# A change to a kernel

A Trainium2 kernel in raw Bass. Each change is traced through the code before it is run; then its result is given, and at the end why.

## The inputs

From the reference program:

~~~python
D_MODEL = 1024
BATCH = 1
SEQ = 128
DEPTH = 1
DEC_BATCH = 1
DEC_SEQ = 1024
PAST_LEN = 128
GRID_W = 64
D_MIX = D_MODEL
D_POOL = D_MIX // 2
POOL_WINDOWS = (2, 4, 8, 16)
POOL_GROUP = D_POOL // len(POOL_WINDOWS)
D_SSM = D_MIX - D_POOL
SSM_P = 16
SSM_G = D_SSM // SSM_P
SSM_N = 64
D_FF = 4 * D_MODEL
EPS = 1e-6
kernel_name = "hybrid_pool_s5_dit_prefix_step"
F32 = jnp.float32
_drawn_inputs = setup_inputs
def setup_inputs(seed: int = 0) -> dict:
    key = jax.random.key(seed)
    ks = iter(jax.random.split(key, 40))
    def nrm(shape, scale):
        return jax.random.normal(next(ks), shape, F32) * scale
    n_idx = jnp.arange(SSM_N, dtype=F32)
    return {
        "x_prompt": nrm((BATCH, SEQ, D_MODEL), 1.0),
        "x_sample": nrm((DEC_BATCH, DEC_SEQ, D_MODEL), 1.0),
        "state_ssm": nrm((DEC_BATCH, DEPTH, 2, SSM_G, SSM_N, 2), 0.3),
        "c": nrm((DEC_BATCH, D_MODEL), 1.0),
        "c_ctx": nrm((D_MODEL,), 1.0),
        "norm_mix": 1.0 + nrm((DEPTH, D_MODEL), 0.02),
        "norm_mlp": 1.0 + nrm((DEPTH, D_MODEL), 0.02),
        "w_ada": nrm((DEPTH, D_MODEL, 6 * D_MODEL), 0.5 * D_MODEL ** -0.5),
        "b_ada": nrm((DEPTH, 6 * D_MODEL), 0.02),
        "w_in": nrm((DEPTH, D_MODEL, D_MIX), D_MODEL ** -0.5),
        "w_out": nrm((DEPTH, D_MIX, D_MODEL), D_MIX ** -0.5),
        "pool_w": nrm((DEPTH, len(POOL_WINDOWS), POOL_GROUP, POOL_GROUP), POOL_GROUP ** -0.5),
        "pool_scale": 1.0 + nrm((DEPTH, D_POOL), 0.1),
        "ssm_a_re": -0.5 + nrm((DEPTH, 2, SSM_G, SSM_N), 0.01),
        "ssm_a_im": math.pi * n_idx + nrm((DEPTH, 2, SSM_G, SSM_N), 0.01),
        "ssm_log_dt": jax.random.uniform(next(ks), (DEPTH, 2, SSM_G), F32,
                                         math.log(1e-3), math.log(1e-1)),
        "ssm_b_re": nrm((DEPTH, 2, SSM_G, SSM_N, SSM_P), (0.5 / SSM_P) ** 0.5),
        "ssm_b_im": nrm((DEPTH, 2, SSM_G, SSM_N, SSM_P), (0.5 / SSM_P) ** 0.5),
        "ssm_c_re": nrm((DEPTH, 2, SSM_G, SSM_P, SSM_N), (0.5 / SSM_N) ** 0.5),
        "ssm_c_im": nrm((DEPTH, 2, SSM_G, SSM_P, SSM_N), (0.5 / SSM_N) ** 0.5),
        "ssm_d": nrm((DEPTH, SSM_G, SSM_P), 1.0),
        "ssm_w_glu": nrm((DEPTH, D_SSM, D_SSM), D_SSM ** -0.5),
        "w_mlp1": nrm((DEPTH, D_MODEL, D_FF), D_MODEL ** -0.5),
        "w_mlp2": nrm((DEPTH, D_FF, D_MODEL), D_FF ** -0.5),
        "norm_out": 1.0 + nrm((D_MODEL,), 0.02),
    }
def setup_inputs(seed=0):
    import zlib
    import numpy as np
    out = dict(_drawn_inputs(seed))
    spreads = {}
    factors = {'state_ssm': 4.738,
     'norm_mix': 3.119,
     'norm_mlp': 6.582,
     'pool_scale': 2.874,
     'ssm_a_re': 4.353,
     'ssm_c_re': 5.579,
     'ssm_c_im': 5.411,
     'norm_out': 2.856}
    for name, (base, spread) in spreads.items():
        noise = np.random.default_rng([zlib.crc32(name.encode()), seed]).standard_normal(out[name].shape)
        drawn = base * np.exp(spread * noise) if base else spread * noise
        out[name] = __import__('jax').numpy.asarray(drawn.astype(out[name].dtype))
    for name, factor in factors.items():
        out[name] = (out[name] * factor).astype(out[name].dtype)
    return out
~~~

## The kernel

This version passes the check below. Parts that the changes do not touch are left out, as marked.

~~~python
import concourse.bass as bass
from concourse import mybir
F32 = mybir.dt.float32
F32R = mybir.dt.float32r
ALU = mybir.AluOpType
ACT = mybir.ActivationFunctionType
P = 128
D = 1024
KB = D // P
LAT, CTX = 1024, 128
T = LAT + CTX
TT = T // P
TG = 384
NG = T // TG
L = 8
CL, CC = LAT // L, CTX // L
CH = CL + CC
NR, NK = 16, CH // 16
KL = CL // 16
G, N, SP = 32, 64, 16
Q = 2 * G
DFF = 4 * D
FC = 256
NFC = DFF // FC
ROWS, GW = 16, 64
EPS = 1e-6
MAGIC = 1.5 * 2.0 ** 23
TWO_PI = (6.28125, 1.93500518798828125e-3, 3.0199159819e-7)
PITCH = GW + 8
PADDED = 31 * PITCH + 8
FLAT_CTX = ROWS * PITCH + 8
FLAT = FLAT_CTX + CTX + 8
# ... lines 33 to 48 stand in the diff
          ssm_w_glu, w_mlp1, w_mlp2, norm_out, inv_count, y_prompt, y_sample, new_state):
    V, S, PE, GP = nc.vector, nc.scalar, nc.tensor, nc.gpsimd
    def at(name, shape, offset, dt=F32):
        return nc.alloc_sbuf_tensor_at(name, list(shape), dt, offset=offset)
    R_X, R_W, R_RAW, R_A, R_U, R_P, R_S, R_C = (RESERVED + k * 512 for k in (0, 144, 208, 240, 304, 340, 376, 395))
    XH = at("x_hi", [P, KB, T], R_X, F32R)
    XL = at("x_lo", [P, KB, T], R_X + 36 * KBYTE, F32R)
    WH = [at(f"w_hi{i}", [P, 1024], R_W + i * 8 * KBYTE, F32R) for i in range(4)]
    WL = [at(f"w_lo{i}", [P, 1024], R_W + i * 8 * KBYTE + 4 * KBYTE, F32R) for i in range(4)]
    RAW = [at(f"raw{i}", [P, 1024], R_RAW + i * 4 * KBYTE) for i in range(4)]
    XS = [at(f"x_tile{i}", [P, D], R_W + 4 * i * KBYTE if i < 6 else R_A + 4 * (i - 1) * KBYTE) for i in range(TT)]
    SQ0 = at("square_dump0", [P, D], R_A + 16 * KBYTE)
# ... lines 61 to 67 stand in the diff
    def tiny(name, shape):
        n = 4
        for x in shape[1:]:
            n *= x
        small[0] += (n + 31) // 32 * 32
        return at(name, shape, small[0] - (n + 31) // 32 * 32)
    LDT, DT = tiny("log_dt", [P, Q]), tiny("dt", [P, Q])
    AR, AI, EX, TH, KT, RT = (tiny(n, [P, Q]) for n in ("a_re", "a_im", "growth", "angle", "turns", "rest"))
    SR, SH, C0, NUM, DEN, RD = (tiny(n, [P, Q]) for n in ("sine", "half_sine", "cosine", "nom", "den", "rden"))
    M1, M2, M3, M4 = (tiny(f"m{i}", [P, Q]) for i in range(4))
    ZR, ZS, ZT, ZU = (tiny(n, [P, Q]) for n in ("z_re", "z_im_signed", "z_re_signed", "z_im_neg"))
    ZI = tiny("z_im", [P, Q])
    SGN = tiny("sign", [P, 1])
    TB = tiny("b_tmp", [P, Q, SP])
    PT = [tiny(f"pow_tmp{i}", [P, 4, Q]) for i in range(2)]
    assert small[0] <= R_P
    B1 = at("b_bar", [P, Q, SP], R_C)
    PR = at("pow_re", [P, L + 1, Q], R_C + 4096)
    PI = at("pow_im", [P, L + 1, Q], R_C + 6400)
    ID = at("identity", [P, P], R_C + 8704)
    AQ = at("a8_im_signed", [P, Q], R_C + 9216)
    ADA = [at(f"ada_cols{i}", [P, 2, KB], R_C + 9728 + 64 * i) for i in range(4)]
    COL = at("vector_cols", [P, 36], R_C + 9984)
    CONST = at("constants", [P, 4], R_C + 10144)
    EPSB, CSG, ONE = CONST[:, 0:1], CONST[:, 1:2], CONST[0:1, 2:4]
# ... lines 93 to 96 left out
    WB = [at("to_state_a", [P, 2, GB, P], R_A), at("to_state_b", [P, 2, GB, P], R_W + 16 * KBYTE)]
    U = [at(f"u_chunks{i}", [P, GB, CH], R_U + i * 9216) for i in range(2)]
    H = [at("states_a", [P, G, NR, NK], R_P), at("states_b", [P, G, NR, NK], R_X + 18 * KBYTE)]
    E = [at("block_sums_a", [P, G, NK], R_S + 7680), at("block_sums_b", [P, G, NK], R_X + 72448)]
    FIN = at("ctx_final", [P, Q], R_C + 9472)
    CA = [at("from_state_a", [P, 2, GB, P], R_X), at("from_state_b", [P, 2, GB, P], R_W)]
    LOC = [at("local_a", [P, GB, P], R_X + 36 * KBYTE), at("local_b", [P, GB, P], R_X + 54 * KBYTE)]
    KKA = at("kernels_a", [SP, GB, 15, SP], R_W + 16 * KBYTE)
    KK = [[KKA[:, 0:8], KKA[:, 8:16]],
          [at(f"kernels_b{h}", [SP, 8, 15, SP], o)[:] for h, o in enumerate((R_X + 62 * KBYTE, R_X + 44 * KBYTE))]]
    Y = [at(f"y_chunks{i}", [P, GB, CH], R_U + i * 9216) for i in range(2)]
    C1 = at("c_signed", [P, Q, SP], R_A + 6 * KBYTE)
    C2 = at("c_turned", [P, Q, SP], R_A + 10 * KBYTE)
    TPQ = at("fold_pq", [P, 1152], R_S)
# ... lines 111 to 113 left out
    DD = at("d_diag", [SP, G, SP], R_S + 7680)
    ROW2 = [at("ada_row2_0", [2, 512], R_X + 16 * KBYTE)[0:2, :], at("ada_row2_1", [34, 512], R_S + 7680)[32:34, :]]
    POOL = at("pool_in", [P, 4, T], R_A + 14336)
    PB = [at(f"sums{i}", [P, PADDED], R_X + 8960 * i) for i in range(2)]
    RZ = at("column_sums", [P, PADDED], R_X + 36 * KBYTE)
    PAD0 = at("padded", [P, FLAT], R_X + 36 * KBYTE + 8960)
    CTXB = at("ctx_sums", [P, CTX], R_X + 36 * KBYTE + 14144)
    PWS = at("pool_w_sb", [P, 4, P], R_X + 36 * KBYTE + 15872)
    INV = at("inv_count_b", [P, T], R_S + 4608)
    ACC = at("acc", [P, TT, D], R_U)
    YR = at("y_rows", [P, 4, T], R_U)
    YH = at("y_hi", [P, 4, TG], R_A, F32R)
    YL = at("y_lo", [P, 4, TG], R_A + 6 * KBYTE, F32R)
# ... lines 127 to 129 left out
    GBT = at("gate_b", [P, 2, D], R_C)
    GLUW = [(at(f"glu_w_hi{i}", [P, 1024], R_P + 8 * i * KBYTE, F32R), at(f"glu_w_lo{i}", [P, 1024], R_P + (8 * i + 4) * KBYTE, F32R))
            for i in range(2)]
    POOLW = [(at(f"pool_w_hi{i}", [P, 1024], R_A + 8 * i * KBYTE, F32R), at(f"pool_w_lo{i}", [P, 1024], R_A + (8 * i + 4) * KBYTE, F32R))
             for i in range(4)]
    FH = at("f_hi", [P, 2, T], R_A, F32R)
    FL = at("f_lo", [P, 2, T], R_A + 9 * KBYTE, F32R)
    RL = [at(f"relu{i}", [P, TG], R_A + 18 * KBYTE + 1536 * i) for i in range(2)]
    FT = [at(f"f_tmp{i}", [P, TG], R_A + 21 * KBYTE + 1536 * i) for i in range(2)]
    BT = [at(f"gated{i}", [P, 512], R_A + 24 * KBYTE + 2048 * i) for i in range(4)]
    W2G = [at(f"w2_gated{i}", [P, D], R_A + (24 + 4 * i) * KBYTE) for i in range(2)]
    XN = [at(f"xn_tile{i}", [P, D], R_W + (16 + 4 * i) * KBYTE) for i in range(2)]
    HT1 = [at(f"h1_tile{i}", [P, KB, P], R_W + (24 + 4 * i) * KBYTE) for i in range(2)]
    NO = at("norm_out_b", [P, D], R_S + 4608)
    SQ = at("square_dump", [P, D], R_S)
    XT = [at("x_again0", [P, D], R_S + 4608), at("x_again1", [P, D], R_S)]
    BANK = [nc.alloc_psum_tensor(f"bank{i}", [P, 512], F32) for i in range(8)]
# ... lines 147 to 149 left out
    GD = scratch("gates", (2, 2, D))
    names = ["raw0", "raw1", "raw2", "raw3", "ada_used", "w_hi", "w_split", "mm_act", "mm_dve", "ev_act",
             "ev_dve", "vec_in", "dtab_in", "b_in", "bias0_in", "xt0", "xt1", "xt2", "xt3", "xt4", "xt5", "xt6", "xt7", "xt8", "id_ready", "id_zero", "sgn_ready",
             "dve", "powers", "chain", "silu_done", "ada_mm", "row_ready", "ada_cols",
# ... lines 154 to 169 left out
    N_ADA0, N_IN, N_ADA2, N_HALF, N_GLU = 16, 8, 2 * (KB + 1), 4, 2
    FIRST_IN = N_ADA0
    FIRST_ADA2 = FIRST_IN + N_IN
# ... lines 173 to 178 left out
    PARTS = [1, 0, 2, 3, 4, 5]
# ... lines 180 to 199 left out
    def y_split(g):
        if g == NG - 1:
            return YH[:], YL[:]
        cols = slice((g + 1) * TG, (g + 2) * TG)
        return XH[:, 4:KB, cols], XL[:, 4:KB, cols]
    def turn_banks(t):
        return (BANK[4], BANK[5]) if t % 2 == 0 else (BANK[6], BANK[7])
# ... lines 207 to 237 left out
    def wb_bank(k):
        n = WB_ORDER.index(k)
        return BANK[4 + n % 4] if n < 8 else BANK[5 + (n - 8) % 3]
    @block.sync
    def _(sp):
        def free(n):
# ... lines 244 to 246 left out
            if m < FIRST_IN:
                sp.wait_ge(s.ada_used, m + 1)
            elif m < FIRST_ADA2:
                sp.wait_ge(s.w_split, m - FIRST_IN + 1)
# ... lines 251 to 257 left out
        def load_ada(n, part, k):
            load(n, RAW[n % 4][:], ada_v[:, k, part * D:(part + 1) * D])
        def load_ada_unit(u):
            n = FIRST_ADA2 + u
            part, k = 2 + u // (KB + 1), u % (KB + 1)
            if k < KB:
                load_ada(n, part, k)
            else:
                load(n, RAW[n % 4][0:1, :], b_ada[:, part * D:(part + 1) * D])
        def load_in(i):
            n = FIRST_IN + i
            load(n, RAW[n % 4][:].rearrange("p (k f) -> p k f", k=KB), in_v[:, :, IN_MB[i] * P:(IN_MB[i] + 1) * P])
# ... lines 270 to 274 left out
        for i in range(N_ADA0):
            load_ada(i, PARTS[i // KB], i % KB)
# ... lines 277 to 286 left out
        def load_rows(first, row0, i):
            n = first + i
            load(n, RAW[n % 4][:], w_out[0, (row0 + i) * P:(row0 + i + 1) * P, :])
# ... lines 290 to 307 left out
        for i in range(N_GLU):
            n = FIRST_GLU + i
            load(n, RAW[n % 4][:].rearrange("p (k f) -> p k f", k=2), glu_v[:, 2 * i:2 * i + 2, :])
# ... lines 311 to 330 left out
        def load_mlp(i, f0, col):
            n = FIRST_MLP + i
            if i < 2:
                dst, src = RAW[n % 4][:].rearrange("p (k f) -> p k f", k=4), w1_v[:, 4 * i:4 * i + 4, col]
            else:
                dst, src = RAW[n % 4][:], w_mlp2[0, f0, :]
# ... lines 337 to 355 left out
    def _(gp):
        GP.memset(ID[:], 0.0).then_inc(s.id_zero, 1)
        gp.wait_ge(s.id_zero, 1)
        GP.affine_select(out=ID[:], in_=ID[:], compare_op=ALU.not_equal, fill=1.0, base=0, pattern=[[-1, P]],
                         channel_multiplier=1).then_inc(s.id_ready, 1)
        gp.wait_ge(s.id_ready, 1)
# ... lines 362 to 365 left out
        GP.memset(ONE[:], 1.0).then_inc(s.sgn_ready, 1)
# ... lines 367 to 400 left out
        def skip_weights():
# ... lines 402 to 404 left out
            GP.tensor_tensor(DD[:], DD[:], ID[0:SP, 0:SP].unsqueeze(1).to_broadcast([SP, G, SP]), ALU.mult).then_inc(s.dd_ready, 1)
# ... lines 406 to 480 left out
    def _(act):
# ... lines 482 to 485 left out
        for k in range(2):
            part = PARTS[k]
            act.dma_start(BIAS0[:, k * D:(k + 1) * D], b_ada[:, part * D:(part + 1) * D]).then_inc(s.bias0_in, 16)
# ... lines 489 to 501 left out
        def stats(t, src, dump, base):
            S.activation(dump, src, ACT.Square, accum_out=STAT[0][:, t:t + 1]).then_inc(s.sq, 1)
            act.wait_ge(s.sq, base + t + 1)
            S.activation(STAT[1][:, t:t + 1], STAT[0][:, t:t + 1], ACT.Sqrt, bias=EPSB[:], scale=1.0 / D).then_inc(s.root, 1)
        def affine(t, ht, ada, base):
# ... lines 507 to 511 left out
            for k in range(4, KB):
                S.activation(ht[t % len(ht)][:, k, :], turn_banks(t)[1][:, (k - 4) * P:(k - 3) * P], ACT.Identity,
                             scale=ADA[ada][:, cond, k:k + 1], bias=ADA[ada + 1][:, cond, k:k + 1]).then_inc(s.aff_a, 1)
        def round_hi(t, ht, base):
            act.wait_ge(s.aff_a, 4 * (base + t + 1))
            act.wait_ge(s.aff_d, 4 * (base + t + 1))
            S.activation(XH[:, :, t * P:(t + 1) * P], ht[t % len(ht)][:], ACT.Copy).then_inc(s.h_hi, 1)
        def split_hi(w, n):
            raw_landed(act, n)
            if w < N_IN:
                if w >= 2:
                    act.wait_ge(s.in_mm, IN_END[w - 2] + 1)
                elif w == 1:
                    act.wait_ge(s.tr, 4)
            elif w < W_OUT2:
                act.wait_ge(s.y_mm, 8)
            elif w < W_OUT2 + 2:
                act.wait_ge(s.loc_in0, 16 * 2 * L)
            elif w < W_OUT1:
                act.wait_ge(s.y_mm, 16)
            elif w < W1:
                act.wait_ge(s.mm_act, A_STRAIGHT)
                if w > W_OUT1:
                    act.wait_ge(s.mix_pool, 3)
                    act.wait_ge(s.map_mm, 12)
            else:
# ... lines 538 to 554 stand in the diff
        for t in range(TT):
            if t + 1 < TT:
                affine(t + 1, HT0, 0, 0)
            round_hi(t, HT0, 0)
            if t < 2:
                split_hi(t, FIRST_IN + t)
        def turned_wb(k):
            b, d, i = k // 8, k // 4 % 2, k % 4
            act.wait_ge(s.wbt_mm, WB_ORDER.index(k) + 1)
            S.activation(WB[b][:, d, 4 * i:4 * i + 4, :].rearrange("p q c -> p (q c)"), wb_bank(k)[:], ACT.Copy)\
             .then_inc(s.wb_ready, 1)
        def project(a):
            i, g = IN_SEQ[a]
            act.wait_ge(s.in_mm, a + 1)
            src = BANK[a % 4][:, 0:TG]
            if a == 0:
                act.wait_ge(s.tabs, 3)
            if i < 4:
                if i >= 2:
                    act.wait_ge(uds[i - 2], 16)
                dst = PROJ[i % 2]
                by_pos = dst[:].rearrange("p j (r k) -> p j r k", r=NR)
                if g < 2:
                    S.activation(by_pos[:, 3 * g:3 * g + 3, :, 0:KL], lat_jrk(src), ACT.Copy).then_inc(s.in_ev, 1)
                else:
                    S.activation(by_pos[:, 6:8, :, 0:KL], lat_jrk(src[:, 0:256]), ACT.Copy).then_inc(s.in_part, 1)
                    S.activation(by_pos[:, :, :, KL], src[:, 256:384].rearrange("p (j c) -> p j c", c=CC), ACT.Copy).then_inc(s.in_ev, 1)
# ... lines 582 to 584 left out
            else:
                dst = POOL[:, i - 4, :]
                dl = dst[:, 0:LAT].rearrange("p (k r j) -> p j r k", j=L, r=NR)
                if g < 2:
                    S.activation(dl[:, 3 * g:3 * g + 3], lat_jrk(src), ACT.Copy).then_inc(s.in_ev, 1)
                else:
                    S.activation(dl[:, 6:8], lat_jrk(src[:, 0:256]), ACT.Copy).then_inc(s.in_part, 1)
                    S.activation(dst[:, LAT:T].rearrange("p (c j) -> p j c", j=L),
                                 src[:, 256:384].rearrange("p (j c) -> p j c", c=CC), ACT.Copy).then_inc(s.in_ev, 1)
        def states_out(i):
            b, d, g0 = i // 16, i // 4 % 2, 8 * (i // 8 % 2) + 2 * (i % 4)
            act.wait_ge(s.st_mm, i + 1)
            src = BANK[4 + i % 4 if b == 0 else i % 4][:, 0:2 * CH].rearrange("p (g r k) -> p g r k", g=2, r=NR)
            q = d * GB + g0
            body, edge = (src[:, :, 0:NR - 1, :], src[:, :, NR - 1, :]) if d == 0 else (src[:, :, NR - 1:0:-1, :], src[:, :, 0, :])
            S.activation(H[b][:, q:q + 2, 1:NR, :], body, ACT.Copy).then_inc(s.st_part, 1)
            S.activation(E[b][:, q:q + 2, :], edge, ACT.Copy).then_inc(s.st_act, 1)
        def sign_c(t, by):
            act.wait_ge(s.cs_in, 64)
            S.activation(t[:], t[:], ACT.Copy, scale=by).then_inc(s.c_ready, 1)
        for a in range(NG * N_IN):
            i, g = IN_SEQ[a]
            project(a)
            for k in WB_AT.get(a, ()):
                turned_wb(k)
            if g == NG - 1 and i + 2 < N_IN:
                split_hi(i + 2, FIRST_IN + i + 2)
            if a in STATES_AT:
                for p_ in range(8 * STATES_AT.index(a), 8 * STATES_AT.index(a) + 8):
# ... lines 614 to 620 left out
        def pad(gi):
# ... lines 622 to 627 left out
            S.activation(pad_rows, POOL[:, gi, 0:LAT].rearrange("p (r c) -> p r c", c=GW), ACT.Copy).then_inc(s.pad_act, 1)
            S.activation(pad_ctx, POOL[:, gi, LAT:T], ACT.Copy).then_inc(s.pad_act, 1)
        n_half = [0]
        def ada_row(part, hf):
            n = n_half[0]
            n_half[0] += 1
            row = ROW2[0 if part < 4 else 1]
            act.wait_ge(s.ada_used, N_ADA0 + (KB + 1) * (part - 1))
            if part == 2:
                act.wait_ge(s.in_mm, 24)
            elif part == 4:
# ... lines 639 to 641 left out
            for i in range(2):
                S.activation(row[:, 256 * i:256 * i + 256], BANK[4 + part % 2][64 * hf + 32 * i:64 * hf + 32 * i + 2, 0:256], ACT.Copy)\
                 .then_inc(s.row2, 1)
            if part in (2, 5):
                act.wait_ge(s.row2, 2 * (n + 1))
                act.dma_start(GD[0 if part == 2 else 1, :, hf * 512:hf * 512 + 512], row).then_inc(s.gates_w, 16)
        def ada_col(part, hf):
            act.wait_ge(s.cols2, 2 * (part - 3) + hf + 1)
            cols = BANK[4 + part % 2][:, 256 + 8 * hf:264 + 8 * hf].rearrange("p (k a) -> p a k", a=2)
            S.activation(ADA[3 if part == 3 else 2][:, :, 4 * hf:4 * hf + 4], cols, ACT.Copy).then_inc(s.acts, 1)
        def kernels_out(b, i):
# ... lines 653 to 656 left out
            S.activation(KK[b][h][:, jj:8:4].rearrange("p n e c -> p n (e c)"),
                         BANK[6 + h][32 * jj:32 * jj + SP, 0:480].rearrange("p (n f) -> p n f", n=2), ACT.Copy).then_inc(s.kk_ready, 1)
        def y_out(b, i):
            act.wait_ge(s.y_mm, 8 * b + i + 1)
            src = BANK[i % 4][:, 0:2 * CH].rearrange("p (g r k) -> p g r k", g=2, r=NR)
# ... lines 662 to 664 left out
        def map_bank(i):
            return BANK[i % 4] if i < 6 else BANK[(4, 5, 7)[i % 3]]
        def map_out(i):
            act.wait_ge(s.map_mm, NG * (i // NG + 1))
            gi, ((cols, ks), has_ctx) = i // NG, map_parts(i)
            by = COL[:, 32 + gi:33 + gi]
            S.activation(by_block(POOL[:, gi, :], ks), in_order(map_bank(i)[:, cols]), ACT.Copy, scale=by).then_inc(s.map_ev, 1)
            if has_ctx:
                S.activation(ctx_by_chunk(POOL[:, gi, :]), map_bank(i)[:, 256:384].rearrange("p (c j) -> p c j", j=L), ACT.Copy, scale=by)\
                 .then_inc(s.map_ev, 1)
        def mix_hi(gi):
            act.wait_ge(s.pooled, 4)
            act.wait_ge(s.map_ev, map_evs(8))
            S.activation(XH[:, gi, :], POOL[:, gi, :], ACT.Copy).then_inc(s.mix_hi, 1)
        def map_hi(g):
            act.wait_ge(s.map_mm, 10 + g)
            (cols, ks), has_ctx = map_parts(g)
            S.activation(by_block(XH[:, 3, :], ks), in_order(map_bank(9 + g)[:, cols]), ACT.Copy, scale=COL[:, 35:36]).then_inc(s.mix_hi, 1)
            if has_ctx:
                S.activation(ctx_by_chunk(XH[:, 3, :]), map_bank(9 + g)[:, 256:384].rearrange("p (c j) -> p c j", j=L), ACT.Copy,
                             scale=COL[:, 35:36]).then_inc(s.mix_hi, 1)
        for hf in range(2):
            ada_row(2, hf)
# ... lines 688 to 706 left out
        for hf in range(2):
            ada_row(5, hf)
# ... lines 709 to 718 left out
        def y_hi(b):
# ... lines 720 to 722 left out
            for g, q in enumerate((s.yr0, s.yr1, s.yr2)):
                act.wait_ge(q, 16 * (4 if g == 2 else 2) * (b + 1))
                S.activation(y_split(g)[0][:, 2 * b:2 * b + 2], YR[:, 2 * b:2 * b + 2, g * TG:(g + 1) * TG], ACT.Copy)\
# ... lines 726 to 734 left out
        for g in range(NG):
            for m in range(4):
# ... lines 737 to 739 left out
                S.activation(SZ[a % 2][:], BANK[a % 4][:, 0:TG], ACT.Sigmoid).then_inc(s.ev_act, 1)
                a += 1
        act.wait_ge(s.so, 12)
        for o_ in range(18):
            act.wait_ge(s.mm_dve, o_ + 1)
            S.activation(ACC[:, o_ // 2, (o_ % 2) * 512:(o_ % 2) * 512 + 512], BANK[o_ % 4][:], ACT.Copy).then_inc(s.part_ev, 1)
# ... lines 746 to 760 left out
        for t in range(1, TT + LAG + 1):
# ... lines 762 to 771 left out
            if u < TT:
                act.wait_ge(s.root_inv, u + 1)
                S.activation(XN[u % 2][:], ACC[:, u, :], ACT.Copy, scale=STAT[2][:, u:u + 1]).then_inc(s.xn, 1)
# ... lines 775 to 777 left out
        def w_hi_loop(ch, i, ahead):
# ... lines 779 to 784 left out
            S.activation(w_split_bufs(w)[0][:], RAW[n % 4][:], ACT.Copy).then_inc(s.w_hi, 1)
        def relu_out(ch, i):
# ... lines 787 to 789 left out
            S.activation(RL[i % 2][:], BANK[i % 4][:, 0:TG], ACT.Relu).then_inc(s.ev_act, 1)
# ... lines 791 to 797 left out
        def act_final_chunk():
            ch = NFC - 1
            for i in range(6):
                if i in (2, 3):
                    act.wait_ge(s.w2_gated, i - 1)
                    act.wait_ge(s.mm_dve, ch * 18 + B_STRAIGHT)
                    S.activation(w_split_bufs(W1 + i)[0][:], W2G[i - 2][:], ACT.Copy).then_inc(s.w_hi, 1)
                relu_out(ch, i)
            for i in range(2):
                act.wait_ge(s.mm_act, ch * 6 + (A_STRAIGHT + 6))
                S.activation(w_split_bufs(W1 + i)[0][:], RAW[(FIRST_MLP + 2 + i) % 4][:], ACT.Copy).then_inc(s.w_hi, 1)
# ... lines 809 to 811 left out
        for n, t in enumerate(FINAL_ORDER):
# ... lines 813 to 817 left out
            S.activation(STAT[1][:, t:t + 1], STAT[0][:, t:t + 1], ACT.Sqrt, bias=EPSB[:], scale=1.0 / D).then_inc(s.root, 1)
    @block.vector
    def _(dve):
# ... lines 821 to 860 left out
        def to_state(n, tmp, ops=(0, 1, 2)):
            b, d, h = TABLES[n]
            gs = slice(b * GB + 8 * h, b * GB + 8 * h + 8)
            q0 = d * G + gs.start
            out = WB[b][:, d, 8 * h:8 * h + 8, :].rearrange("n g (j p) -> n g j p", p=SP)
            powers = [t_[:, L - 1::-1, q0:q0 + 8] if d == 0 else t_[:, 0:L, q0:q0 + 8] for t_ in (PR, PI)]
            pr, pi = (t_.rearrange("n e q -> n q e").unsqueeze(3).to_broadcast([P, 8, L, SP]) for t_ in powers)
            b1, b2 = (t_[:, q0:q0 + 8, :].unsqueeze(2).to_broadcast([P, 8, L, SP]) for t_ in (B1, BY))
            tmp = tmp[:, 0:8 * P].rearrange("n (g j p) -> n g j p", g=8, p=SP)
            if 0 in ops:
                tt(tmp, b2, pi, ALU.mult).then_inc(s.dve, 1)
                count[0] += 1
            if 1 in ops:
                tt(out, b1, pr, ALU.mult).then_inc(s.dve, 1)
                count[0] += 1
            if 2 in ops:
                dve.wait_ge(s.dve, count[0])
                tt(out, out, tmp, ALU.add).then_inc(s.wbt, 1)
                dve.wait_ge(s.wbt, n + 1)
        def from_state(b, d, h):
# ... lines 881 to 885 left out
            tmp = TPQ[:, 0:8 * P].rearrange("n (g j p) -> n g j p", g=8, p=SP)
# ... lines 887 to 908 left out
        def split_lo(w, n):
            dve.wait_ge(s.w_hi, w + 1)
            hi, lo = w_split_bufs(w)
            tt(lo[:], RAW[n % 4][:], hi[:].bitcast(F32), ALU.subtract).then_inc(s.w_split, 1)
        def ada_scale(dst, cols, norm, hf):
            for cond in range(2):
                then(stt(dst[:, cond, 4 * hf:4 * hf + 4], cols[:, cond, :], 1.0,
                         COL[:, norm + 4 * hf:norm + 4 * hf + 4], ALU.add, ALU.mult))
# ... lines 917 to 922 left out
            bi = PI[:, n, :].unsqueeze(1).to_broadcast([P, n, Q])
            lo, hi = slice(1, n + 1), slice(n + 1, 2 * n + 1)
            then(tt(PR[:, hi, :], PR[:, lo, :], br, ALU.mult))
            then(tt(PT[0][:, 0:n, :], PI[:, lo, :], bi, ALU.mult))
            then(tt(PI[:, hi, :], PR[:, lo, :], bi, ALU.mult))
            then(tt(PT[1][:, 0:n, :], PI[:, lo, :], br, ALU.mult))
            then(tt(PR[:, hi, :], PR[:, hi, :], PT[0][:, 0:n, :], ALU.subtract))
            ins = tt(PI[:, hi, :], PI[:, hi, :], PT[1][:, 0:n, :], ALU.add)
            if n < 4:
                then(ins)
            else:
                ins.then_inc(s.powers, 1)
                dve.wait_ge(s.powers, 1)
        dve.wait_ge(s.b_in, 64)
        def zq(z):
            return z[:].unsqueeze(2).to_broadcast([P, Q, SP])
        then(tt(B1[:], BX[:], zq(ZR), ALU.mult))
        then(tt(TB[:], BY[:], zq(ZS), ALU.mult))
        then(tt(B1[:], B1[:], TB[:], ALU.add))
        then(tt(BY[:], BY[:], zq(ZT), ALU.mult))
# ... lines 943 to 955 stand in the diff
            else:
                V.tensor_copy(ADA[1][:, :, 4 * (k - 2):4 * (k - 2) + 4], cols).then_inc(s.ada0, 1)
        dve.wait_ge(s.ada0, 2)
        affine(0, HT0, 0, 0)
        for t in range(TT):
# ... lines 961 to 974 stand in the diff
            p_, q_ = (t_[:, 0:n].rearrange("p (q r k) -> p q r k", q=nq, r=nr) for t_ in (TP, TQ))
            if level == 0:
                o = q0 // GB * G + b * GB + q0 % GB
                ar, ai = PR[:, L, o:o + nq], AQ[:, o:o + nq]
            else:
                ar, ai = (t_[level - 1][:, b * G + q0:b * G + q0 + nq] for t_ in (AR_, AI_))
            ar, ai = (v.unsqueeze(2).unsqueeze(3).to_broadcast([P, nq, nr, nk]) for v in (ar, ai))
            tt(q_[0:N], src[N:P], ai[N:P], ALU.mult).then_inc(s.dve, 1)
            tt(q_[N:P], src[0:N], ai[0:N], ALU.mult).then_inc(s.dve, 1)
            tt(p_, src, ar, ALU.mult).then_inc(s.dve, 1)
            count[0] += 3
            dve.wait_ge(s.dve, count[0])
            tt(dst, dst, p_, ALU.add).then_inc(s.dve, 1)
            count[0] += 1
            dve.wait_ge(s.dve, count[0])
            return tt(dst, dst, q_, ALU.add)
        def scan(b, between):
            hb = H[b]
            step = [0]
            def up(level, q0, nq, src, dst):
# ... lines 995 to 1074 left out
            for st in range(gi + 1):
                back, ahead = halves(st)
                ext = w // 2 - (1 << st)
                dst = PB[st % 2]
                then(tt(rows(dst, -ext, ROWS + ext), rows(src, -ext - back, ROWS + ext - back),
                        rows(src, -ext + ahead, ROWS + ext + ahead), ALU.add))
                src = dst
            lat_in = POOL[:, gi, 0:LAT].rearrange("p (r c) -> p r c", c=GW)
            dve.wait_ge(s.inv_in, 16 * (gi + 1))
            then(tt(CTXB[:], CTXB[:], INV[:, LAT:T], ALU.mult))
            tt(rows(src, 0, ROWS), rows(src, 0, ROWS), INV[:, 0:LAT].rearrange("p (r c) -> p r c", c=GW), ALU.mult).then_inc(s.inv_read, 1)
            dve.wait_ge(s.inv_read, gi + 1)
            then(tt(POOL[:, gi, LAT:T], CTXB[:], POOL[:, gi, LAT:T], ALU.subtract))
            tt(lat_in, rows(src, 0, ROWS), lat_in, ALU.subtract).then_inc(s.pooled, 1)
            dve.wait_ge(s.pooled, gi + 1)
        def gate_out(i):
            t, n = i // 2, i % 2
            a = ACC[:, t, n * 512:n * 512 + 512]
            dve.wait_ge(s.mm_dve, 18 + i + 1)
            tt(a, a, BANK[(18 + i) % 4][:], ALU.add).then_inc(s.ev_dve, 1)
# ... lines 1095 to 1108 stand in the diff
        dve.wait_ge(s.chain, 32)
        scan(0, beside_first)
        dve.wait_ge(s.c_ready, 2)
        dve.wait_ge(s.in_mm, 24)
        for b in range(2):
            for d in range(2):
                for h in range(2):
                    from_state(b, d, h)
        scan(1, lambda k: None)
        for w in range(N_GLU):
            split_lo(W_GLU + w, FIRST_GLU + w)
        for gi in range(2):
            pool_window(gi)
        for w in range(2):
            split_lo(W_OUT2 + w, FIRST_OUT2 + w)
        dve.wait_ge(s.gates_w, 16 * 4)
        dve.wait_ge(s.fin_mm, 1)
        V.tensor_copy(STO[:], BANK[6][0:Q, 0:P].rearrange("q (r n) -> q n r", r=2)).then_inc(s.fin_ready, 1)
        dve.wait_ge(s.acts, 4)
        for cond in range(2):
# ... lines 1129 to 1134 left out
        for w in range(2, N_HALF):
            split_lo(W_OUT2 + w, FIRST_OUT2 + w)
        a = 0
        for g in range(NG):
            cols = slice(g * TG, (g + 1) * TG)
            for m in range(4):
# ... lines 1141 to 1143 left out
                tt(SO[:], SZ[a % 2][:], YR[:, m, cols], ALU.mult).then_inc(s.so, 1)
                dve.wait_ge(s.so, a + 1)
                then(V.tensor_copy(XH[:, 4 + m, cols], SO[:]))
                tt(XL[:, 4 + m, cols], SO[:], XH[:, 4 + m, cols].bitcast(F32), ALU.subtract).then_inc(s.mix_ready, 1)
                a += 1
        pool_window(2)
        split_lo(W_OUT1, FIRST_OUT1)
# ... lines 1151 to 1154 left out
        for g in range(NG):
            (cols, ks), has_ctx = map_parts(g)
            bank = BANK[(4, 5, 7)[g]]
            dve.wait_ge(s.mix_hi, (4, 5, 7)[g])
            for n, k in enumerate(range(ks.start, ks.stop)):
                stt(by_block(XL[:, 3, :], k), in_order(bank[:, cols])[:, n], COL[:, 35:36], by_block(XH[:, 3, :], k).bitcast(F32),
# ... lines 1161 to 1164 left out
        for w in range(1, N_HALF):
            split_lo(W_OUT1 + w, FIRST_OUT1 + w)
        dve.wait_ge(s.gb_in, 16)
        for t in range(TT + LAG + 1):
# ... lines 1169 to 1171 left out
            if t in (2, 3):
                split_lo(W1 + t - 2, FIRST_MLP + t - 2)
# ... lines 1174 to 1183 left out
        def lo_loop(ch, i, ahead):
# ... lines 1185 to 1187 left out
            tt(lo[:], RAW[n % 4][:], hi[:].bitcast(F32), ALU.subtract).then_inc(s.w_split, 1)
        def square(ch, i):
            g, m = i // 2, i % 2
            cols = slice(g * TG, (g + 1) * TG)
# ... lines 1192 to 1197 left out
            V.tensor_copy(FH[:, m, cols], FT[i % 2][:]).then_inc(s.sqr, 1)
            dve.wait_ge(s.sqr, ch * 12 + (2 * i + 2))
            tt(FL[:, m, cols], FT[i % 2][:], FH[:, m, cols].bitcast(F32), ALU.subtract).then_inc(s.f_ready, 1)
        def gate(ch, i):
# ... lines 1202 to 1204 left out
            tt(BT[i % 4][:], BANK[(6 + i) % 4][:], GBT[:, cond, (i % 2) * 512:(i % 2) * 512 + 512], ALU.mult).then_inc(s.ev_dve, 1)
# ... lines 1206 to 1215 left out
        def final_chunk():
            ch = NFC - 1
            dve.wait_ge(s.acc, ADDED + ch * 18)
            for i in range(6):
                if i in (0, 1):
                    n = FIRST_MLP + 2 + i
                    dve.wait_ge(raw_in[n % 4], ch * 16 + 16 * (n // 4 + 1))
                    tt(W2G[i][:], RAW[n % 4][:], GBT[:, 0, :], ALU.mult).then_inc(s.w2_gated, 1)
# ... lines 1224 to 1228 left out
            for i in range(18):
# ... lines 1230 to 1232 left out
                if t < L:
                    tt(a, a, BANK[(6 + i) % 4][:], ALU.add).then_inc(s.acc, 1)
                else:
                    tt(BT[n][:], BANK[(6 + i) % 4][:], GBT[:, 1, n * 512:n * 512 + 512], ALU.mult).then_inc(s.gated_ctx, 1)
                    dve.wait_ge(s.gated_ctx, n + 1)
                    tt(a, a, BT[n][:], ALU.add).then_inc(s.acc, 1)
                if i in (1, 2):
                    hi, lo = w_split_bufs(W1 + i - 1)
                    dve.wait_ge(s.w_hi, ch * 4 + (W1 + 4 + i))
                    tt(lo[:], RAW[(FIRST_MLP + 1 + i) % 4][:], hi[:].bitcast(F32), ALU.subtract).then_inc(s.w_split, 1)
                if i >= 3 and i % 2 == 1:
                    final(i // 2 - 1)
        def final(n):
            t = FINAL_ORDER[n]
            dve.wait_ge(s.root, 2 * TT + n + 1)
            then(V.reciprocal(STAT[2][:, t:t + 1], STAT[1][:, t:t + 1]))
            stt(ACC[:, t, :], ACC[:, t, :], STAT[2][:, t:t + 1], NO[:], ALU.mult, ALU.mult).then_inc(s.y_final, 1)
        with dve.Fori(0, NFC - 1) as ch:
            chunk(ch)
        dve.wait_ge(s.no_in, 16)
        final_chunk()
        final(TT - 1)
    @block.tensor
    def _(pe):
        mm = PE.matmul
        def three(out, stat, mov, first, last):
            (sh_, sl), (mh, ml) = stat, mov
# ... lines 1260 to 1287 stand in the diff
                pe.wait_ge(s.aff_d, 4 * (base + t - 1))
                pe.wait_ge(s.aff_a, 4 * (base + t - 1))
            for k in range(KB):
                last = PE.transpose(turn_banks(t)[k // 4][:, (k % 4) * P:(k % 4 + 1) * P], src[:, k * P:(k + 1) * P], ID[:])
            last.then_inc(s.tr, 1)
        def project(a, k0, k1):
            i, g = IN_SEQ[a]
            if k0 == 0:
                if g == 0:
                    pe.wait_ge(s.w_split, i + 1)
                if i == 0:
                    pe.wait_ge(s.h_lo, 3 * (g + 1))
# ... lines 1300 to 1306 stand in the diff
                last = three(BANK[a % 4][:, 0:TG], (wh[:, k], wl[:, k]),
                             (XH[:, k, g * TG:(g + 1) * TG], XL[:, k, g * TG:(g + 1) * TG]), k == 0, k == KB - 1)
            if k1 == KB:
                last.then_inc(s.in_mm, 1)
        for t in range(TT):
            if t == 1:
                pe.wait_ge(s.ada0, 2)
            turn_tile(t, XS[t], 0)
            if t in BESIDE:
                project(*BESIDE[t])
        def turn_wb(k):
            b, d, i = k // 8, k // 4 % 2, k % 4
            n = WB_ORDER.index(k)
            pe.wait_ge(s.wbt, TABLES.index((b, d, i // 2)) + 1)
            if k == 0:
                pe.wait_ge(s.aff_a, 4 * TT)
                pe.wait_ge(s.aff_d, 4 * TT)
            if 4 <= n < 8:
                pe.wait_ge(s.wb_ready, n - 3)
            elif 8 <= n < 11:
# ... lines 1327 to 1329 left out
            for q in range(4):
                last = PE.transpose(wb_bank(k)[:, q * P:(q + 1) * P], WB[b][:, d, 4 * i + q, :], ID[:])
            last.then_inc(s.wbt_mm, 1)
        def states(i):
# ... lines 1334 to 1343 left out
            bank = BANK[4 + i % 4 if b == 0 else i % 4]
            for n in range(2):
                last = mm(bank[:, n * CH:(n + 1) * CH], WB[b][:, d, g0 + n, :], U[b][:, g0 + n, :], start=True, stop=True)
            last.then_inc(s.st_mm, 1)
        def ada_unit2(u):
            part, k = 2 + u // (KB + 1), u % (KB + 1)
            n = FIRST_ADA2 + u
            raw_landed(pe, n)
            if k == 0:
                if part == 2:
                    pe.wait_ge(s.st_act, 16)
                elif part == 4:
                    pe.wait_ge(s.gates_w, 16 * 2)
                elif part == 5:
                    pe.wait_ge(s.acts, 2)
            cv = COL[:, 0:16].rearrange("p (a k) -> p a k", a=2)[:, :, k % KB]
            for j in range(4):
                o = BANK[4 + part % 2][32 * j:32 * j + 2, 0:256]
                if k < KB:
                    last = mm(o, cv, RAW[n % 4][:, 256 * j:256 * j + 256], start=(k == 0), stop=False, skip_group_check=True)
                else:
                    last = mm(o, ONE[:], RAW[n % 4][0:1, 256 * j:256 * j + 256], start=False, stop=True, skip_group_check=True)
            last.then_inc(s.ada_used, 1)
        for a in range(2, NG * N_IN):
            project(a, 0, KB)
            for k in WB_AT.get(a, ()):
                turn_wb(k)
            if a in STATES_AT:
                for p_ in range(8 * STATES_AT.index(a), 8 * STATES_AT.index(a) + 8):
# ... lines 1373 to 1377 left out
        def ada_turn(part, hf):
            pe.wait_ge(s.row2, 4 * (part - 2) + 2 * (hf + 1))
            for i in range(4):
                o = 256 + 8 * hf + 2 * i
                r0 = 0 if part < 4 else 32
                last = PE.transpose(BANK[4 + part % 2][:, o:o + 2], ROW2[0 if part < 4 else 1][:, i * P:(i + 1) * P],
                                    ID[r0:r0 + 2, r0:r0 + 2])
            last.then_inc(s.cols2, 1)
        def kernel_quad(b, u):
# ... lines 1387 to 1395 left out
            def out(jj, lo, hi):
                return BANK[6 + h][32 * jj:32 * jj + SP, n * 240 + lo:n * 240 + hi]
            for jj, gl, g in quad:
                mm(out(jj, 0, 112), B1[:, G + g, :], CA[b][:, 1, gl, SP:P], start=(n == 0), stop=False, skip_group_check=True)
            for jj, gl, g in quad:
                mm(out(jj, 112, 128), B1[:, G + g, :], C1[:, G + g, :], start=False, stop=False, skip_group_check=True)
            for jj, gl, g in quad:
                mm(out(jj, 112, 128), B1[:, g, :], C1[:, g, :], start=False, stop=False, skip_group_check=True)
            for jj, gl, g in quad:
                mm(out(jj, 128, 240), B1[:, g, :], CA[b][:, 0, gl, 0:112], start=False, stop=True, skip_group_check=True)
            if n == 1:
                for jj in range(4):
                    o = BANK[6 + h][32 * jj:32 * jj + SP, 0:480].rearrange("p (n f) -> p n f", n=2)[:, :, 112:128]
                    g = b * GB + 8 * h + jj
                    last = mm(o, ID[0:SP, 0:SP], DD[:, g:g + 5:4, :], start=False, stop=True, skip_group_check=True)
                last.then_inc(s.kk_mm, 1)
        def y_pair(b, i):
# ... lines 1413 to 1419 left out
            for n in range(2):
                g = 2 * i + n
                o = BANK[i % 4][:, n * CH:(n + 1) * CH]
                mm(o, LOC[b][:, g, :], U[b][:, g, :], start=True, stop=False, skip_group_check=True)
                mm(o, CA[b][:, 0, g, :], H[b][:, g, :, :], start=False, stop=False, skip_group_check=True)
                last = mm(o, CA[b][:, 1, g, :], H[b][:, GB + g, NR - 1::-1, :], start=False, stop=True,
                          skip_group_check=True)
            last.then_inc(s.y_mm, 1)
        def channel_map(i):
# ... lines 1429 to 1440 left out
            out = BANK[i % 4] if i < 6 else BANK[(4, 5, 7)[i % 3]]
            mm(out[:, 0:TG], PWS[:, gi, :], POOL[:, gi, g * TG:(g + 1) * TG], start=True, stop=True).then_inc(s.map_mm, 1)
# ... lines 1443 to 1465 left out
        PE.transpose(BANK[6][0:Q, 0:P], FIN[:], ID[:]).then_inc(s.fin_mm, 1)
# ... lines 1467 to 1469 left out
        def out_block(o_, w0):
# ... lines 1471 to 1477 left out
            for r in range(N_HALF):
                k, (wh, wl) = (4 if o_ < 18 else 0) + r, w_split_bufs(w0 + r)
                last = three(BANK[o_ % 4][:], (XH[:, k, t * P:(t + 1) * P], XL[:, k, t * P:(t + 1) * P]),
                             (wh[:, n * 512:n * 512 + 512], wl[:, n * 512:n * 512 + 512]), r == 0, r == N_HALF - 1)
            last.then_inc(s.mm_dve, 1)
        pe.wait_ge(s.w_split, W_GLU + N_GLU)
        a = 0
        for g in range(NG):
            pe.wait_ge(s.y_split, NG + g + 1)
            yh, yl = y_split(g)
            for m in range(4):
# ... lines 1489 to 1492 left out
                for k in range(4):
                    wh, wl = (v[:].rearrange("p (k f) -> p k f", k=2)[:, k % 2, m * P:(m + 1) * P] for v in w_split_bufs(W_GLU + k // 2))
                    last = three(BANK[a % 4][:, 0:TG], (wh, wl), (yh[:, k], yl[:, k]), k == 0, k == 3)
                last.then_inc(s.mm_act, 1)
                a += 1
        def hidden(ch, outs):
            for i in outs:
# ... lines 1500 to 1505 left out
                for k in range(KB):
                    wh, wl = (v[:].rearrange("p (k f) -> p k f", k=4)[:, k % 4, m * P:(m + 1) * P] for v in w_split_bufs(W1 + k // 4))
                    last = three(BANK[i % 4][:, 0:TG], (wh, wl), (XH[:, k, g * TG:(g + 1) * TG], XL[:, k, g * TG:(g + 1) * TG]),
                                 k == 0, k == KB - 1)
                last.then_inc(s.mm_act, 1)
        def back(ch):
            pe.wait_ge(s.w_split, ch * 4 + (W1 + 4))
            for i in range(18):
# ... lines 1514 to 1519 left out
                for r in range(2):
                    wh, wl = w_split_bufs(W1 + 2 + r)
                    last = three(BANK[(6 + i) % 4][:], (FH[:, r, t * P:(t + 1) * P], FL[:, r, t * P:(t + 1) * P]),
                                 (wh[:, n * 512:n * 512 + 512], wl[:, n * 512:n * 512 + 512]), r == 0, r == 1)
                last.then_inc(s.mm_dve, 1)
        def back_final():
            ch = NFC - 1
            pe.wait_ge(s.w_split, ch * 4 + (W1 + 4))
            for i in range(18):
# ... lines 1529 to 1536 left out
                for r in range(2):
                    wh, wl = w_split_bufs(W1 + (2 if t < L else 0) + r)
                    last = three(BANK[(6 + i) % 4][:], (FH[:, r, t * P:(t + 1) * P], FL[:, r, t * P:(t + 1) * P]),
                                 (wh[:, n * 512:n * 512 + 512], wl[:, n * 512:n * 512 + 512]), r == 0, r == 1)
                last.then_inc(s.mm_dve, 1)
# ... lines 1542 to 1573 left out
_OUTS = [(CTX, D), (LAT, D), (1, 1, 2, G, N, 2)]
# ... lines 1575 to 1624 left out
~~~

## The check

Each version is built for the chip and then run in the instruction-level simulator with its race detector on. The run must end, and the outputs must be finite and agree with the reference within bounds. A version can fail by a data race, a semaphore race, a deadlock, NaN or inf, wrong values, a read of memory that it has not written, or a refusal by the build. The simulator fills memory that was never written with NaN and refuses most reads of bytes that still belong to an earlier tile.

## Change 1, to the kernel above

~~~diff
--- before.py
+++ after.py
@@ -33,16 +33,16 @@
 GB = G // 2
 MAP_AT = (6, 10)
 C_AT = (13, 17)
-STATES_AT = (5, 7)
+STATES_AT = (6, 8)
 ADA_AT = {14: 0, 16: 1, 18: 2, 21: 3, 22: 4, 23: 5}
-SPLIT_AT = (2, 8, 14, 19)
+SPLIT_AT = (2, 5, 9, 14)
 FINAL_ORDER = (0, 1, 2, 3, 8, 4, 5, 6, 7)
-WB_AT = {2: (0, 1), 3: (4, 5), 4: (2, 3), 5: (6, 7), 23: tuple(range(8, 16))}
+WB_AT = {3: (0, 1), 4: (2, 3), 5: (4, 5, 6, 7), 23: tuple(range(8, 16))}
 WB_ORDER = [k for a in sorted(WB_AT) for k in WB_AT[a]]
 TABLES = [(0, 0, 0), (0, 0, 1), (0, 1, 0), (0, 1, 1), (1, 1, 0), (1, 1, 1), (1, 0, 0), (1, 0, 1)]
 IN_SEQ = [(0, 0), (1, 0), (0, 1), (0, 2), (1, 1), (1, 2)] + [(i, g) for i in range(2, 8) for g in range(NG)]
 IN_END = {i: a for a, (i, g) in enumerate(IN_SEQ)}
-BESIDE = {4: (0, 0, 3), 5: (0, 3, 6), 6: (0, 6, 8), 7: (1, 0, 3), 8: (1, 3, 8)}
+BESIDE = {5: (0, 0, 3), 6: (0, 3, 6), 7: (0, 6, 8), 8: (1, 0, 8)}
 KBYTE = 1024
 RESERVED = 16 * KBYTE + 128
 def build(nc, x_prompt, x_sample, state_ssm, vectors, w_ada, b_ada, w_in, w_out, pool_w, ssm_a_re, ssm_a_im, ssm_log_dt, ssm_b_re, ssm_b_im, ssm_c_re, ssm_c_im, ssm_d,
@@ -61,7 +61,7 @@
     TPB = at("table_tmp", [P, D], R_A + 16 * KBYTE)
     HT0 = [at(f"h_tile{i}", [P, KB, P], o) for i, o in enumerate((R_S, R_P, R_P + 10 * KBYTE))]
     BIAS0 = at("ada_bias0", [1, 2048], R_P)
-    ROW0 = at("ada_row0", [2, 512], R_P + 8 * KBYTE)
+    ROW0 = [at("ada_row0", [2, 512], R_P + 8 * KBYTE), at("ada_row1", [2, 512], R_X)]
     BX = at("b_re_im", [P, Q, SP], R_P + 10 * KBYTE)
     BY = at("b_im_re", [P, Q, SP], R_P + 14 * KBYTE)
     small = [R_U]
@@ -538,17 +538,22 @@
                 act.wait_ge(s.mm_dve, 18)
             S.activation(w_split_bufs(w)[0][:], RAW[n % 4][:], ACT.Copy).then_inc(s.w_hi, 1)
         act.wait_ge(s.tabs, 2)
+        def first_row(part, hf):
+            n = 2 * part + hf
+            act.wait_ge(s.ada_mm, part + 1)
+            if n >= 2:
+                act.wait_ge(s.ada_cols, n - 1)
+            for i in range(2):
+                j = 2 * hf + i
+                S.activation(ROW0[hf][:, 256 * i:256 * i + 256], BANK[part][32 * j:32 * j + 2, 0:256], ACT.Copy).then_inc(s.row_ready, 1)
         for t in range(TT):
             act.wait_ge(x_in[t], 16)
             stats(t, XS[t][:], SQ0[:], 0)
-        n_row = 0
-        for part in range(2):
-            for hf in range(2):
-                act.wait_ge(s.ada_mm, part + 1)
-                if n_row:
-                    act.wait_ge(s.ada_cols, n_row)
-                S.activation(ROW0[:], BANK[2 * part + hf][0:2, :], ACT.Copy).then_inc(s.row_ready, 1)
-                n_row += 1
+            if t == 5:
+                for hf in range(2):
+                    first_row(0, hf)
+        for hf in range(2):
+            first_row(1, hf)
         act.wait_ge(s.ada0, 2)
         act.wait_ge(s.tabs, 3)
         affine(0, HT0, 0, 0)
@@ -943,13 +948,10 @@
         then(tt(TB[:], BX[:], zq(ZU), ALU.mult))
         tt(BY[:], BY[:], TB[:], ALU.add).then_inc(s.tabs, 1)
         dve.wait_ge(s.tabs, 3)
-        to_state(0, TPQ)
-        to_state(1, TPQ)
         for t in range(TT):
             normed(t, XS[t][:], XS[t][:], 0)
-        to_state(2, TPQ)
-        dve.wait_ge(s.ada_cols, 4)
         for k in range(4):
+            dve.wait_ge(s.ada_cols, k + 1)
             cols = BANK[7][:, 64 + 8 * k:72 + 8 * k].rearrange("p (k a) -> p a k", a=2)
             if k < 2:
                 ada_scale(ADA[0], cols, 16, k)
@@ -961,14 +963,10 @@
             if t + 1 < TT:
                 affine(t + 1, HT0, 0, 0)
             if t == 0:
-                to_state(3, TPB, (0,))
-            if t == 4:
-                to_state(4, TPB, (0,))
+                to_state(0, TPB, (0,))
             round_lo(t, HT0, 0)
             if t < 2:
                 split_lo(t, FIRST_IN + t)
-            if t == 3:
-                to_state(3, TPB, (1, 2))
         def fold(b, level, q0, nq, src, dst):
             nr, nk = src.shape[2], src.shape[3]
             n = nq * nr * nk
@@ -1095,14 +1093,17 @@
             dve.wait_ge(s.ev_dve, i + 1)
             tt(a, a, GBT[:, 0 if t < L else 1, n * 512:n * 512 + 512], ALU.mult).then_inc(s.gated, 1)
         dve.wait_ge(s.h_lo, TT)
-        to_state(4, TPB, (1, 2))
+        to_state(0, TPB, (1, 2))
+        for n in range(1, 4):
+            to_state(n, TPB)
+        split_lo(2, FIRST_IN + 2)
+        to_state(4, TPB)
         to_state(5, TPB)
-        to_state(6, TPB)
-        split_lo(2, FIRST_IN + 2)
         def beside_first(k):
             if k == 1:
+                split_lo(3, FIRST_IN + 3)
+                to_state(6, TPB)
                 to_state(7, TPB)
-                split_lo(3, FIRST_IN + 3)
             if k in SPLIT_AT:
                 w = 4 + SPLIT_AT.index(k)
                 split_lo(w, FIRST_IN + w)
@@ -1260,28 +1261,35 @@
             mm(out, sh_, mh, start=first, stop=False)
             mm(out, sh_, ml, start=False, stop=False)
             return mm(out, sl, mh, start=False, stop=last)
-        def ada_unit(n, banks, k):
+        def ada_unit(part, k):
+            n = part * KB + k
             raw_landed(pe, n)
             cv = COL[:, 0:16].rearrange("p (a k) -> p a k", a=2)[:, :, k]
-            for hf in range(2):
-                last = mm(BANK[banks[hf]][0:2, :], cv, RAW[n % 4][:, hf * 512:hf * 512 + 512], start=(k == 0), stop=False)
+            for j in range(4):
+                last = mm(BANK[part][32 * j:32 * j + 2, 0:256], cv, RAW[n % 4][:, 256 * j:256 * j + 256], start=(k == 0), stop=False,
+                          skip_group_check=True)
             last.then_inc(s.ada_used, 1)
+        def first_turn(n):
+            pe.wait_ge(s.row_ready, 2 * (n + 1))
+            for i in range(4):
+                last = PE.transpose(BANK[7][:, 64 + 8 * n + 2 * i:66 + 8 * n + 2 * i], ROW0[n % 2][:, i * P:(i + 1) * P], ID[0:2, 0:2])
+            last.then_inc(s.ada_cols, 1)
         pe.wait_ge(s.silu_done, 1)
         for part in range(2):
             for k in range(KB):
-                ada_unit(part * KB + k, (2 * part, 2 * part + 1), k)
+                ada_unit(part, k)
+                if part == 1 and k == KB - 2:
+                    pe.wait_ge(s.id_ready, 1)
+                    for n in range(2):
+                        first_turn(n)
             pe.wait_ge(s.bias0_in, 32)
             pe.wait_ge(s.sgn_ready, 3)
-            for hf in range(2):
-                last = mm(BANK[2 * part + hf][0:2, :], ONE[:], BIAS0[:, part * D + hf * 512:part * D + hf * 512 + 512],
-                          start=False, stop=True)
+            for j in range(4):
+                last = mm(BANK[part][32 * j:32 * j + 2, 0:256], ONE[:], BIAS0[:, part * D + 256 * j:part * D + 256 * j + 256],
+                          start=False, stop=True, skip_group_check=True)
             last.then_inc(s.ada_mm, 1)
-        pe.wait_ge(s.id_ready, 1)
-        for k in range(4):
-            pe.wait_ge(s.row_ready, k + 1)
-            for i in range(4):
-                last = PE.transpose(BANK[7][:, 64 + 8 * k + 2 * i:66 + 8 * k + 2 * i], ROW0[:, i * P:(i + 1) * P], ID[0:2, 0:2])
-            last.then_inc(s.ada_cols, 1)
+        for n in range(2, 4):
+            first_turn(n)
         def turn_tile(t, src, base):
             pe.wait_ge(s.xn, base + t + 1)
             if t >= 2:
@@ -1300,7 +1308,7 @@
                 if a >= 4:
                     pe.wait_ge(s.in_ev, a - 3)
                 else:
-                    pe.wait_ge(s.row_ready, a + 1)
+                    pe.wait_ge(s.row_ready, 8)
             wh = WH[i % 2][:].rearrange("p (k f) -> p k f", k=KB)
             wl = WL[i % 2][:].rearrange("p (k f) -> p k f", k=KB)
             for k in range(k0, k1):
~~~

### Trace

1. Hunks in order.
- Constants: `STATES_AT` (5,7)→(6,8), `SPLIT_AT` (2,8,14,19)→(2,5,9,14), `WB_AT` regrouped so `WB_ORDER` becomes 0..15, `BESIDE` one tile later.
- `ROW0` becomes two buffers; the second is 2 KiB at `R_X`, inside `XH`.
- ACT: `first_row` reads `BANK[part]` in four quadrants, adding 2 to `row_ready` per call; part 0 moves into the stats loop at t=5.
- DVE: tables 0 to 3 move after the tile loop, and the `ada_cols` wait becomes per k.
- DVE tail: tables 0 to 5 surround `split_lo(2)`; tables 6 and 7 follow `split_lo(3)` at k=1.
- PE: `ada_unit` writes four [2,256] outputs, and `first_turn` 0 and 1 run inside part 1.
- PE project: `row_ready` waits for 8.

2. Are the new `ada_unit` outputs legal? `BANK[part][32*j:32*j+2, 0:256]` starts at partitions 0, 32, 64, 96, each in its own quadrant. The Trainium skill's PSUM page says `first_mm` clears bits per bank and quadrant, so the four starts at k=0 do not disturb one another. K=128 fits `cv`, and the bias step is K=1 with `ONE` [1,2]. The bias columns `part*D+256*j` cover 0..2047. The result is the same vector.

3. Are the row halves right? For hf=1, j=2,3 go to `ROW0[1]` columns 0 and 256. `first_turn(n)` takes `ROW0[n % 2]`, and n=2*part+hf. It waits for `row_ready` 2, 4, 6, 8, exactly two increments per row from one in-order engine. Reuse: `first_row(1,0)` has n=2 and waits for `ada_cols` 1, so turn 0 has read `ROW0[0]`; n=3 waits for 2. Closed.

4. Does `ROW0[1]` collide with `XH`? `round_hi(0)` follows `act.wait_ge(s.ada0, 2)`, and `ada0` reaches 2 only after DVE waited for `ada_cols` 4. All four turns are then complete. `BIAS0`, under `HT0[1]`, is finished too, since turn 3 follows `ada_mm` 2. Lines 93 to 96 are left out, so another early user of `R_X` cannot be ruled out.

5. Can the interleaved turns deadlock? After unit 14, PE waits for `row_ready` 2, then 4. ACT needs `ada_mm` 1, already given after part 0, and `x_in[0..5]`. RAW loads through n=18 need at most `ada_used` 15, which unit 14 gives. Where the x tiles are issued is left out. If they precede load 19, nothing blocks. No printed cycle is visible.

6. Is `BANK[7]` accessed by two engines at once? DVE now reads columns 64+8k after `ada_cols` k+1, while PE may write columns 64+8(k+1). The bytes are disjoint, so values cannot change. The old wait for 4 kept the engines apart; the new one does not. For k=0, DVE arrives after `normed(8)`, about when ACT is at `first_row(1,0)` and PE at `first_turn(2)`. The PSUM page calls a same-bank, same-quadrant overlap a collision on silicon. Whether the check judges byte-disjoint columns this way is not shown. This stays open as a real exposure.

7. Banks 0 to 3 for projection: `row_ready` 8 means both ada banks are read before `project(0)`. `BESIDE` t=5,6,7 gives k 0-3, 3-6, 6-8 for a=0; t=8 gives a=1 with k 0-8. Each increments `in_mm` once. At t=5, `h_lo` 3 needs the transposes of tiles 0 to 3, which are issued; `w_split` 1 and 2 come from DVE trips t=0 and 1. No cycle.

8. `TPB` shares bytes with `SQ0`. The first table write is at trip t=0, after `normed(8)` waited for the last root, itself behind the last square. Splitting table 0 into op 0 and ops (1,2) leaves `TPB` untouched between, because no other `to_state` runs there.

9. Transposes. `turn_wb(0,1)` at a=3 need `wbt` 1; k=2,3 at a=4 need 2; k=4..7 at a=5 need 3 and 4. DVE gives all four before `split_lo(2)`, which waits for ACT `split_hi(2)` at a=3, behind only `turned_wb(0,1)`. n=4..7 wait for `wb_ready` 1..4, produced at a=3 and 4. k=0 still waits for the affine reads of banks 4 to 7. `WB_ORDER.index` serves both engines.

10. `POOL` begins at `R_A`+14336, over the end of `WB[0]` and over `TPB`. Its first write is at a=12, needing `w_split` 5. DVE gives that at k=2, after tables 6 and 7 at k=1. States 8..15 on `WB[0]` run at a=8, before the a=12 matmuls. Ordered.

11. Splits. k=1: `w_hi` 4 comes at a=5. k=2: `w_hi` 5 at a=8, requiring only `w_split` 3. k=5: `w_hi` 6 at a=11, requiring 4. k=9 and 14: a=14 and 17, requiring 5 and 6. ADA units 1, 2, 3 at a=16, 18, 21 need `w_split` 6, 7, 8, all given by then. No loop arises.

12. `BY` lies at `R_P`+14K. `states_out(12..15)` writes `H[0]` q=24..31, bytes 13824..18432, over `BY`. Tables 4 to 7 still read `BY`. Before the change, table 7 likewise ran at k=1, reading bytes 15872..16384, so some guard must exist; the waits in `states` and ACT lines 614 to 620 are left out. A wait for `wbt` 8 would also cover tables 4 to 6; a wait for `w_split` 4 would no longer cover tables 6 and 7.

13. Could states use a stale `WB`? States 0..3 reuse banks 4..7, last read by n=4..7. If the hidden waits protect those banks, `wb_ready` is 8 by state 3, before state 4 needs k=4.

14. Weighing. Printed counts, slots and semaphore values agree. The riskiest new access is the DVE read of `BANK[7]` beside PE turns, closed for its bytes by `dve.wait_ge(s.ada_cols, k + 1)` but not for the bank; second is the unseen `BY` guard. The forecast is a pass, with a race as the main alternative.

Verdict before the run: it passes the check (chance of passing: 60 in 100).

### Result

The version failed with a data race.

~~~text
PsumBankConflict: PSUM bank conflict (core 0): DVE READ(bank7) and the earlier PE WRITE(bank7) both use PSUM bank 7, partitions 0-31, and nothing orders them: the earlier instruction is PE instruction #72 and engine DVE is only synchronized with PE instructions through #68.
Prior Instruction I-3494 :  PE Matmult out=[dt.float32@bank7_set+78:[[512, 128], [1, 2]]] in=[dt.float32@identity_112_set:[[128, 2], [1, 2]], dt.float32@ada_row1_79_set+384:[[512, 2], [1, 128]]] start_tensor_calc=True stop_tensor_calc=True is_transpose=True tile_size=(32, 128) tile_position=(0, 0)  update:S[ada_cols]++1
Current Instruction I-1986 : DVE TensorScalarPtr wait:S[ada_cols]>=1 out=[dt.float32@ada_cols0_114_set:[[16, 128], [1, 4]]] in=[dt.float32@bank7_set+64:[[512, 128], [2, 4]], 1, dt.float32@vector_cols_118_set+16:[[36, 128], [1, 4]]] op0=AluOpType.add reverse0=False op1=AluOpType.mult reverse1=False apply_transpose=False is_tensor_scalar_addr=False is_scalar_tensor_tensor=True is_tensor_tensor_scan=False negate_second_output=False  update:S[dve]++1
~~~

## Trying a fix

Step 6 found this fault. PE #72 is the last transpose of `first_turn(1)`, at column 78. DVE, synchronized through PE #68, reads from column 64 after `ada_cols` 1. Turns 2 and 3 would meet the same reads, so DVE must wait for all four.

~~~diff
--- before.py
+++ after.py
@@ -951,6 +951,6 @@
         for t in range(TT):
             normed(t, XS[t][:], XS[t][:], 0)
+        dve.wait_ge(s.ada_cols, 4)
         for k in range(4):
-            dve.wait_ge(s.ada_cols, k + 1)
             cols = BANK[7][:, 64 + 8 * k:72 + 8 * k].rearrange("p (k a) -> p a k", a=2)
             if k < 2:
~~~

`ada_cols` 4 follows the last transpose into `BANK[7]`, so every DVE read is ordered after all four turns. PE next writes that bank in `turn_tile(1)`, behind `ada0` 2. The turns need ACT rows and no later DVE work, so the wait adds no printed cycle. The early turns on PE stay. The left-out guard of `BY` and `H[0]` remains the main chance of a second fault. Chance of passing: 77 in 100.

The patched version passed the check.

The pass confirms that the message's conflict is gone and that no further fault shows in the simulator; the patched version was not run on a chip. The patch cures the fault: all four turns end before the first read. It gives up the change's per-turn wait, and with it the overlap of DVE reads with later turns. "the last transpose into `BANK[7]`" is only the last of the turns, since `turn_tile(1)` transposes into it later.

## Why change 1 failed

The rule is the Trainium skill's and the message's: a PE write and a DVE access to one PSUM bank and one 32-partition quadrant must be ordered, even when their columns differ. Before the change, DVE's single wait came after every turn.

On a chip, the PSUM page reports that such overlaps raise `PSUM_COLLISION` and mostly return wrong read data, disjoint columns included. Harm needs the accesses to coincide. Turn 1 may be long done by the read, but turns 2 and 3 are equally unordered with it and likely closer in time. Not run.

The trace in hindsight. Step 6 found the place and left it open. It wrote "The bytes are disjoint, so values cannot change", which contradicts the PSUM page: colliding readers mostly get wrong data even at disjoint columns. Its remark that whether the check judges such columns "is not shown" was true of the check's text, which names a data race and no PSUM bank conflict; the message shows that the check does judge them.

Step 6 guessed at timing and paired k=0 with `first_turn(2)`. The detector goes by order, and the first unordered writer is `first_turn(1)`. The line `dve.wait_ge(s.ada_cols, k + 1)` beside `last.then_inc(s.ada_cols, 1)` settles it before a run.

Step 14 called the access closed "for its bytes" and "not for the bank", and still forecast a pass. Step 1 is inexact on another point: op 0 of table 0 does not move after the tile loop but runs inside it, at `t == 0`, as step 8 has it.

The `BY` exposure of step 12 is untouched by the repair, and the patched version passed, so the simulator found no fault there; no line that guards it is printed.

To carry over. When one wait for all PE writes into a PSUM bank is split into a wait per piece, check that no later PE write into the same bank and quadrant remains unordered with any of the reads. Disjoint columns do not help.
